# A change to a kernel

A Trainium2 kernel in raw Bass. Each change is traced through the code before it is run; then its result is given, and at the end why.

## The inputs

From the reference program:

~~~python
D_MODEL = 1024
BATCH = 1
SEQ = 256
DEPTH = 2
N_MIXERS = 2
A_HEADS = 8
A_HEAD_DIM = D_MODEL // A_HEADS
MOBA_BLOCK = 256
MOBA_TOPK = 3
MOBA_QCHUNK = 64
R_HEADS = 4
R_QK_DIM = D_MODEL // R_HEADS
R_V_DIM = 2 * D_MODEL // R_HEADS
R_CHUNK = 128
D_FF = 4 * D_MODEL
ROPE_THETA = 10000.0
EPS = 1e-6
NEG = -1e30
N_A = (DEPTH + 1) // 2
N_R = DEPTH // 2
kernel_name = "moba_retention_hybrid_trunk"
_drawn_inputs = setup_inputs
def setup_inputs(seed: int = 0) -> dict:
    key = jax.random.key(seed)
    ks = jax.random.split(key, 12)
    f32 = jnp.float32
    D = D_MODEL
    return {
        "x": jax.random.normal(ks[0], (BATCH, SEQ, D), f32),
        "norm_mix_g": 1.0 + 0.05 * jax.random.normal(ks[1], (DEPTH, D), f32),
        "norm_mlp_g": 1.0 + 0.05 * jax.random.normal(ks[2], (DEPTH, D), f32),
        "a_w_qkv": jax.random.normal(ks[3], (N_A, D, 3 * D), f32) * D ** -0.5,
        "a_q_gain": 1.0 + 0.05 * jax.random.normal(ks[4], (N_A, A_HEAD_DIM), f32),
        "a_k_gain": 1.0 + 0.05 * jax.random.normal(ks[5], (N_A, A_HEAD_DIM), f32),
        "a_w_o": jax.random.normal(ks[6], (N_A, D, D), f32) * D ** -0.5,
        "r_w_in": jax.random.normal(ks[7], (N_R, D, 6 * D), f32) * D ** -0.5,
        "r_w_out": jax.random.normal(ks[8], (N_R, 2 * D, D), f32) * (2 * D) ** -0.5,
        "mlp_w1": jax.random.normal(ks[9], (DEPTH, D, D_FF), f32) * D ** -0.5,
        "mlp_w2": jax.random.normal(ks[10], (DEPTH, D_FF, D), f32) * D_FF ** -0.5,
    }
def setup_inputs(seed=0):
    import zlib
    import numpy as np
    out = dict(_drawn_inputs(seed))
    spreads = {}
    factors = {'a_q_gain': 4.726, 'a_k_gain': 4.112}
    for name, (base, spread) in spreads.items():
        noise = np.random.default_rng([zlib.crc32(name.encode()), seed]).standard_normal(out[name].shape)
        drawn = base * np.exp(spread * noise) if base else spread * noise
        out[name] = __import__('jax').numpy.asarray(drawn.astype(out[name].dtype))
    for name, factor in factors.items():
        out[name] = (out[name] * factor).astype(out[name].dtype)
    return out
~~~

## The kernel

This version passes the check below. Parts that the changes do not touch are left out, as marked.

~~~python
from contextlib import ExitStack, contextmanager
import numpy as np
import concourse.bass as bass
from concourse import mybir
F32 = mybir.dt.float32
F32R = mybir.dt.float32r
BF16 = mybir.dt.bfloat16
ACT = mybir.ActivationFunctionType
ALU = mybir.AluOpType
AX = mybir.AxisListType.X
P = 128
SEQ = 256
D = 1024
FF = 4096
TT = SEQ // P
KD = D // P
KF = FF // P
HA = 8
HR = 4
DK = D // HR
DV = 2 * D // HR
THETA = 10000.0
EPS = 1e-6
NEG = -1e30
RING = 4
AHEAD = RING - 1
CH = 2048
NC = 512
MC = 256
C_QKV = 0
C_WO = C_QKV + 12
C_W1 = [C_WO + 4, 80]
C_W2 = [C_W1[0] + 16, 96]
C_QK = C_W2[0] + 16
C_VG = C_QK + 8
C_WOUT = C_VG + 16
CHUNKS = 112
B_QKV = 0
B_WO = 12
B_W1 = [16, 88]
B_W2 = [48, 120]
B_QK = 52
B_VG = 68
B_WOUT = 84
CROSS_W1 = [0, 24]
CROSS_QK = 16
TOK_WO = 6
TOK_VG = 10
TOK_WOUT = 18
TOK_W2 = [8, 20]
BANK_O = [3, 0]
GAIN = [0, 2, 1, 3]
WO_ORDER = [(0, 0), (1, 0), (0, 1), (1, 1)]
WOUT_ORDER = [(0, 0), (0, 1), (0, 2), (1, 0), (1, 1), (1, 2), (0, 3), (1, 3)]
QKV_ORDER = [0, 2, 1, 3, 4, 5]
SLOTS = 4 * 6 + 4
def attention_schedule():
    at = [[] for _ in range(SLOTS)]
    for k in range(0, SLOTS, 2):
        at[k].append(("high", k // 2 + AHEAD))
        at[LOW_AT.get(k + 1, k + 1)].append(("low", k // 2 + AHEAD))
    for b in range(4):
        for t in range(TT):
            p = 2 * b + t
            at[4 * b + 3 + t] += [("rope", p), ("raw", p)]
            at[4 * b + 4 + t].append(("left", p))
            at[max(4 * b + 4 + t, FACTORS_AT + 1)].append(("var", p))
            at[4 * b + 6 + t].append(("T", p))
    at[SQUARE_AT].append(("square", 0))
    at[FACTORS_AT].append(("factors", 0))
    for i in range(4):
        at[V_AT[i]].append(("v", i))
    for h in range(HA):
        at[S_AT[h]] += [("S", h), ("E", h)]
        at[S_AT[h] + 1].append(("N", h))
        at[P_AT[h]].append(("P", h))
        at[A_AT[h]].append(("A", h))
        at[O_AT[h]].append(("O", h))
    early = ["N", "rope", "high", "low", "v", "raw", "left", "square", "factors", "var", "T", "A", "P", "S", "E"]
    late = ["N", "A", "S", "v", "high", "O", "P", "E", "low"]
    for k in range(SLOTS):
        first_to_last = early if k < LATE else late
        at[k].sort(key=lambda what: (first_to_last.index(what[0]), what[1]))
    return at
SQUARE_AT = 1
FACTORS_AT = 5
S_AT = [12, 13, 15, 17, 20, 21, 22, 23]
P_AT = [14, 15, 17, 19, 22, 23, 24, 25]
A_AT = [20, 21, 21, 22, 24, 25, 26, 26]
O_AT = A_AT
V_AT = [19, 20, 23, 23]
LOW_AT = {17: 18}
LATE = 20
SCHEDULE = attention_schedule()
SQUARES_BEFORE = sum(what == "raw" for k in range(SQUARE_AT + 1) for what, _ in SCHEDULE[k])
PARTS = 3
class Ticks:
    def __init__(self, sem):
        self.sem, self.n, self.shift = sem, 0, 0
    def mark(self, instruction):
        instruction.then_inc(self.sem, 1)
        self.n += 1
        return self.n + self.shift
    def now(self):
        return self.n + self.shift
def program(nc, x_in, tables, a_w_qkv, a_w_o, r_w_in, r_w_out, mlp_w1, mlp_w2,
            out):
    rope_a, rope_r, decay, causal, consts_src, xT_src = tables
    with ExitStack() as ctx:
        def sb(name, shape, dt=F32):
            return ctx.enter_context(nc.sbuf_tensor(name, shape, dt))
        def sem(name):
            return ctx.enter_context(nc.semaphore(name))
        raw = sb("raw", [P, RING, CH])
# ... lines 115 to 131 left out
        nrm = sb("nrm", [P, 8, TT])
# ... lines 133 to 138 left out
        def at(name, offset, shape, dt=F32):
            return nc.alloc_sbuf_tensor_at(name, shape, dt, offset=arena_at + offset)
        KB = 1024
# ... lines 142 to 147 left out
        xT_in = at("xT_in", 24 * KB, [P, KD, SEQ])
# ... lines 149 to 163 left out
        acc = ctx.enter_context(nc.psum_tensor("acc", [P, 4, 512], F32))
        scr = ctx.enter_context(nc.psum_tensor("scr", [P, 4, 512], F32))
# ... lines 166 to 169 left out
        zeros_ready = sem("zeros_ready")
        table_loaded = sem("table_loaded")
        consts_in = sem("consts_in")
        xT_in_ready = [sem(f"xT_in_ready{n}") for n in range(2)]
        tables_in = sem("tables_in")
        mask_in = sem("mask_in")
        tables_r_in = sem("tables_r_in")
# ... lines 177 to 188 left out
        pl = Ticks(sem("pool_step"))
# ... lines 190 to 193 left out
        var_ready = sem("var_ready")
        pow_ready = sem("pow_ready")
        tables_g_ready = sem("tables_g_ready")
# ... lines 197 to 200 left out
        k_scaled = sem("k_scaled")
# ... lines 202 to 231 left out
        def token_chunks(w):
            return w.rearrange("(kg kt p) (n c) -> n kg p kt c", kt=4, p=P, c=NC)
        def feature_chunks(w):
            return w.rearrange("(kt p) (m c) -> m p kt c", p=P, c=MC)
# ... lines 236 to 239 left out
        def tok_view(ring, s):
            return ring[:, s, :].rearrange("p (kt c) -> p kt c", c=NC)
        def feat_view(ring, s):
            return ring[:, s, :].rearrange("p (kt c) -> p kt c", c=MC)
        block = ctx.enter_context(nc.Block())
        @block.sync
        def _(sp):
            def load(g, s, view, src):
                sp.wait_ge(lo_ready, 4 * g + (s + 1))
                sp.dma_start(view(raw, s), src).then_inc(raw_ready[s], 16)
            def load_w1(layer):
                with sp.Fori(0, 4) as i:
                    for s in range(RING):
                        load(i + C_W1[layer] // 4, s, feat_view, w1_w[layer][i * 4 + s])
            def load_w2(layer):
                with sp.Fori(0, 2) as n:
                    for kg in range(8):
                        load(n * 2 + (C_W2[layer] // 4 + kg // 4), kg % 4, tok_view,
                             w2_w[layer][n, kg])
            xv = x_in[0].rearrange("(t p) d -> p t d", p=P)
            def load_qkv(c):
                load(c // 4, c % 4, tok_view, qkv_w[QKV_ORDER[c // 2], c % 2])
            def load_xT(n):
                sp.dma_start(xT_in[:, 4 * n:4 * n + 4, :], xT_src[n]).then_inc(xT_in_ready[n], 16)
            def load_parts(c):
                for kt in range(4):
                    sp.dma_start(tok_view(raw, c)[:, kt, :],
                                 qkv_w[QKV_ORDER[c // 2], c % 2][:, kt, :]).then_inc(part_in[c][kt], 16)
            load_xT(0)
            load_parts(0)
            load_xT(1)
            load_parts(1)
            load_parts(2)
            sp.dma_start(rope_in[:], rope_a).then_inc(tables_in, 16)
            load_qkv(3)
            sp.dma_start(x[:], xv).then_inc(x_in_ready, 16)
            load_qkv(4)
            load_qkv(5)
            sp.dma_start(mask[:], causal).then_inc(mask_in, 16)
            for c in range(6, 12):
                load_qkv(c)
            for s, (n, kg) in enumerate(WO_ORDER):
                load(C_WO // 4, s, tok_view, wo_w[n, kg])
# ... lines 283 to 295 left out
            for n, t in ((0, 0), (0, 1), (1, 0)):
                sp.wait_ge(x_ready, 4 * 3 + 2 * n + t + 1)
                sp.dma_start(ov[:, t, n * NC:(n + 1) * NC],
                             x[:, t, n * NC:(n + 1) * NC]).then_inc(out_done, 16)
            for q in range(2):
                columns = slice(NC + q * SEQ, NC + (q + 1) * SEQ)
                sp.wait_ge(out_quarter_ready, q + 1)
                sp.dma_start(ov[:, 1, columns], x[:, 1, columns]).then_inc(out_done, 16)
            sp.wait_ge(out_done, 16 * 5)
        @block.gpsimd
        def _(pool):
            half_set = pl.mark(nc.gpsimd.memset(half[:], -0.5))
            pool.wait_ge(pl.sem, half_set)
            pool.wait_ge(tables_in, 16)
            for i in range(2):
                for t in range(TT):
                    for part in range(2):
                        pl.mark(nc.gpsimd.tensor_tensor(rope_g[:, i, t, part, :], rope_t[:, t, part, :],
                                                        gains[:, i, :], ALU.mult))
            npow = 0
            def power(dst, src, n):
                nonlocal npow
                npow += 1
                pool.wait_ge(var_ready, npow)
                nc.gpsimd.tensor_tensor(dst, src, half[:, 0:n], ALU.pow).then_inc(pow_ready, 1)
            def norm_power():
                power(nrm[:, 1, :], nrm[:, 0, :], TT)
            pool.wait_ge(pl.sem, pl.now())
            pool.sem_inc(tables_g_ready, 1)
            norm_power()
            for p_i in range(8):
                j, t = p_i // 2, p_i % 2
                ss = head_sums[:, p_i, :]
                if j % 2 == 0:
                    at_q = 24 + 8 * t + 4 * (j // 2)
                    power(small[:, at_q:at_q + 4], ss, 4)
                else:
                    pw = small[:, 8 + 4 * t:12 + 4 * t]
                    power(pw, ss, 4)
                    r4 = rot[:, t, :].rearrange("p (h d) -> p h d", d=P)
                    pool.wait_ge(pow_ready, npow)
                    pool.wait_ge(rot_sum_ready, p_i + 1)
                    nc.gpsimd.tensor_tensor(r4, r4, pw.unsqueeze(2).broadcast_to([P, 4, P]),
                                            ALU.mult).then_inc(k_scaled, 1)
            pool.wait_ge(oT_ready, HA)
            pool.dma_start(rope_r_sb[:], rope_r).then_inc(tables_r_in, 16)
            pool.dma_start(decay_sb[:], decay).then_inc(tables_r_in, 16)
            def mlp(layer):
                norm_power()
# ... lines 345 to 350 left out
        def _(pe):
            pe.sem_inc(used, RING)
            def chunk_in(g, s):
                pe.wait_ge(lo_ready, 4 * g + (s + 1 + RING))
            def three(dst, a_hi, a_lo, b_hi, b_lo, first, last):
                nc.tensor.matmul(dst, a_hi, b_hi, start=first, stop=False)
                nc.tensor.matmul(dst, a_hi, b_lo, start=False, stop=False)
                return nc.tensor.matmul(dst, a_lo, b_hi, start=False, stop=last)
            def token_chunk(c_g, s, first, last, k0, bank0, slot, lhs, after=lambda t: None,
                            close_second=False):
                parts = isinstance(c_g, int) and c_g == 0 and s < PARTS
# ... lines 362 to 384 left out
            def last_chunk(c_g, s, k0, lhs):
# ... lines 386 to 390 left out
                for q in range(2):
# ... lines 392 to 396 left out
                    m.then_inc(last_columns_ready, 1)
            def token_form(g0, s0, n_chunks, bank0, slot, lhs, before=lambda kg: None,
                           between=lambda kg: None, to_end=False):
                for kg in range(n_chunks):
                    if to_end and kg == n_chunks - 1:
                        last_chunk(g0 + (s0 + kg) // RING, (s0 + kg) % RING, 4 * kg, lhs)
                        continue
                    before(kg)
                    token_chunk(g0 + (s0 + kg) // RING, (s0 + kg) % RING, kg == 0,
                                kg == n_chunks - 1, 4 * kg, bank0, slot, lhs,
                                close_second=to_end and kg == n_chunks - 2)
                    between(kg)
            def wide_feature_form(g, s, bank0, hT_need=None):
# ... lines 410 to 421 left out
                m.then_inc(used, 1)
            def transpose_x(norm, kts):
                for t in range(TT):
                    for kt in kts:
                        if t == 0:
                            pe.wait_ge(hT_ready, 8 * norm + kt + 1)
                        pe.wait_ge(x_ready, 4 * (norm - 1) + 2 * (kt // 4) + t + 1)
                        m = nc.tensor.transpose(scr[:, kt % 4, t * P:(t + 1) * P],
                                                x[:, t, kt * P:(kt + 1) * P], ident)
                        if t == 1:
                            m.then_inc(xT_ready, 1)
            def early_x(norm):
                return lambda kg: transpose_x(norm, range(4)) if kg == 0 else None
            hT = (hT_hi, hT_lo)
            pe.wait_ge(zeros_ready, 1)
            for _ in range(6):
                nc.tensor.matmul(acc[:, 3, 0:SEQ], sT[:, 0:P], sT[:, 0:SEQ], start=True, stop=True)
            pe.wait_ge(consts_in, 16)
            def transpose_rot(p_i):
                if p_i // 2 % 2 == 0:
                    pe.wait_ge(rot_sum_ready, p_i + 1)
                else:
                    pe.wait_ge(k_scaled, 2 * (p_i // 4) + p_i % 2 + 1)
                if p_i >= 1:
                    pe.wait_ge(qkT_ready, p_i)
                for h in range(4):
                    m = nc.tensor.transpose(scr[:, 0, h * P:(h + 1) * P],
                                            rot[:, p_i % 2, h * P:(h + 1) * P], ident)
                m.then_inc(rotT_ready, 1)
            def scores(h):
                pe.wait_ge(qkT_ready, 4 + 4 * (h // 4))
                if h >= 1:
                    pe.wait_ge(m_ready, h)
                nc.tensor.matmul(scr[:, 2, 0:P], qkT[:, 0, h, 0:P], qkT[:, 1, h, 0:P],
                                 start=True, stop=True)
                nc.tensor.matmul(scr[:, 2, P:384], qkT[:, 0, h, P:SEQ], qkT[:, 1, h, :],
                                 start=True, stop=True).then_inc(s_ready, 1)
            def transpose_p(h):
                pe.wait_ge(p_ready, h + 1)
                if h >= 1:
                    pe.wait_ge(pT_ready, h)
                b = scr[:, 1, :]
                p = probs[:, h % 3, :]
                nc.tensor.transpose(b[:, 0:P], p[:, 0:P], ident)
                nc.tensor.transpose(b[:, P:2 * P], p[:, P:2 * P], ident)
                nc.tensor.transpose(b[:, 2 * P:384], p[:, 2 * P:384], ident).then_inc(pTp_ready, 1)
            def attend(h):
                pe.wait_ge(v_ready, 2 + 2 * (h // 4))
                pe.wait_ge(pT_ready, h + 1)
                if h == 1:
                    pe.wait_ge(qkT_ready, 8)
                if h >= 2:
                    pe.wait_ge(oT_ready, h - 1)
                bank = scr[:, BANK_O[h % 2], :]
                nc.tensor.matmul(bank[:, 0:SEQ], v_att[:, 0, h * P:(h + 1) * P], pT[:, h % 4, 0:SEQ],
                                 start=True, stop=False)
                nc.tensor.matmul(bank[:, P:SEQ], v_att[:, 1, h * P:(h + 1) * P],
                                 pT[:, h % 4, SEQ:384], start=False, stop=True).then_inc(o_ready, 1)
            def behind(k):
                for what, i in SCHEDULE[k]:
                    if what == "T":
                        transpose_rot(i)
                    elif what == "S":
                        scores(i)
                    elif what == "P":
                        transpose_p(i)
                    elif what == "A":
                        attend(i)
# ... lines 490 to 518 left out
            def z_transposes(h, t):
                pe.wait_ge(z_ready, h * 2 + (t + 1))
                pe.wait_ge(zT_ready, h * 2 + (t + 1))
                for a in range(4):
                    m = nc.tensor.transpose(scr[:, 3, a * P:(a + 1) * P],
                                            sg[:, t, a * P:(a + 1) * P], ident)
                m.then_inc(zTp_ready, 1)
            def head(h, first):
# ... lines 527 to 545 left out
                def decayed(dst, columns, t, first_term, last_term):
                    return three(dst, sT_hi[:, columns], sT_lo[:, columns], v_hi[:, t, :], v_lo[:, t, :],
                                 first_term, last_term)
                decayed(scr[:, 1, :], slice(0, P), 0, True, True).then_inc(y_ready, 1)
                decayed(scr[:, 2, :], slice(P, SEQ), 0, True, False)
                decayed(scr[:, 2, :], slice(SEQ, 384), 1, False, True).then_inc(y_ready, 1)
            head(0, True)
            with pe.Fori(1, HR) as h:
# ... lines 554 to 563 left out
        def _(act):
            def split(g, s):
                act.wait_ge(raw_ready[s], g * 16 + (16 if s >= PARTS else 0))
                act.wait_ge(used, 4 * g + (s + 1))
                nc.scalar.activation(hi[:, s, :], raw[:, s, :], ACT.Copy).then_inc(hi_ready, 1)
            def split_ahead(g, s):
                split(g + (s + AHEAD) // RING, (s + AHEAD) % RING)
            def norm_hi(norm, kts):
                for kt in kts:
                    act.wait_ge(xT_ready, 8 * (norm - 1) + kt + 1)
                    nc.scalar.activation(hT_hi[:, kt, :], scr[:, kt % 4, 0:SEQ], ACT.Copy,
                                         scale=gcol[:, GAIN[norm], kt:kt + 1]).then_inc(hT_hi_ready, 1)
            def norm_squares(norm):
                if norm == 0:
                    act.wait_ge(x_in_ready, 16)
                    if SQUARES_BEFORE:
                        act.wait_ge(squares_qk, 4 * SQUARES_BEFORE)
                    act.wait_ge(table_loaded, 1)
                for t in range(TT):
                    for n in range(2):
                        if norm + t + n > 0:
                            act.wait_ge(ssq_ready, 4 * norm + 2 * t + n)
                        nc.scalar.activation(junk[:], x[:, t, n * NC:(n + 1) * NC], ACT.Square,
                                             accum_out=ssq[:, t, n:n + 1]).then_inc(ssq_ready, 1)
            def first_hi(kts):
                for kt in kts:
                    act.wait_ge(xT_in_ready[kt // 4], 16)
                    nc.scalar.activation(hT_hi[:, kt, :], xT_in[:, kt, :], ACT.Copy,
                                         scale=gcol[:, GAIN[0], kt:kt + 1]).then_inc(hT_hi_ready, 1)
            def part_hi(c):
                for kt in range(4):
                    act.wait_ge(part_in[c][kt], 16)
                    nc.scalar.activation(tok_view(hi, c)[:, kt, :], tok_view(raw, c)[:, kt, :], ACT.Copy
                                         ).then_inc(part_hi_ready if kt < 3 else hi_ready, 1)
            act.dma_start(consts[:], consts_src).then_inc(consts_in, 16)
            act.wait_ge(zeros_ready, 1)
            nc.scalar.activation(junk[:, 0:1], sT[:, 0:1], ACT.Copy).then_inc(table_loaded, 1)
            act.wait_ge(consts_in, 16)
            first_hi(range(4))
            part_hi(0)
            first_hi(range(4, KD))
            part_hi(1)
            part_hi(2)
            def head_squares(p_i):
                j, t = p_i // 2, p_i % 2
                act.wait_ge(rope_read, p_i + 1)
                if p_i >= 1:
                    act.wait_ge(squares_qk, 4 * p_i)
                if p_i == SQUARES_BEFORE:
                    act.wait_ge(ssq_ready, 4)
                for h in range(4):
                    nc.scalar.activation(junk[:, h * P:(h + 1) * P], acc[:, p_i % 4, h * P:(h + 1) * P],
                                         ACT.Square, accum_out=head_sums[:, p_i, h:h + 1]
                                         ).then_inc(squares_qk, 1)
            def v_copy(i):
                j, t = 4 + i // 2, i % 2
                if t == 0:
                    act.wait_ge(tok0_ready, j + 1)
                else:
                    act.wait_ge(used, 2 * j + 2 + RING)
                if i == 0:
                    act.wait_ge(r_ready, 1)
                nc.scalar.activation(v_att[:, t, i // 2 * 512:(i // 2 + 1) * 512], acc[:, i, :], ACT.Copy,
                                     scale=nrm[:, 1, t:t + 1]).then_inc(v_ready, 1)
            def store_qkT(p_i):
                j, t = p_i // 2, p_i % 2
                act.wait_ge(rotT_ready, p_i + 1)
                nc.scalar.copy(qkT[:, j % 2, 4 * (j // 2):4 * (j // 2) + 4, t * P:(t + 1) * P],
                               scr[:, 0, :].rearrange("p (h t) -> p h t", t=P)
                               ).then_inc(qkT_ready, 1)
            def exponentials(h):
                act.wait_ge(m_ready, h + 1)
                for t, (a, b) in enumerate(((0, P), (P, 384))):
                    nc.scalar.activation(probs[:, h % 3, a:b], probs[:, h % 3, a:b], ACT.Exp,
                                         bias=small[:, 48 + 2 * (h % 4) + t:49 + 2 * (h % 4) + t],
                                         scale=small[:, 24 + 8 * t + h:25 + 8 * t + h],
                                         accum_out=small[:, 56 + 2 * (h % 4) + t:57 + 2 * (h % 4) + t]
                                         ).then_inc(e_ready, 1)
            def store_pT(h):
                act.wait_ge(pTp_ready, h + 1)
                if h >= 4:
                    act.wait_ge(o_ready, h - 3)
                nc.scalar.copy(pT[:, h % 4, :], scr[:, 1, 0:384]).then_inc(pT_ready, 1)
            def head_hi(h):
                act.wait_ge(o_ready, h + 1)
                nc.scalar.activation(oT_hi[:, h, :], scr[:, BANK_O[h % 2], 0:SEQ], ACT.Copy).then_inc(oT_hi_ready, 1)
# ... lines 650 to 707 left out
            def store_zT(h, t):
                act.wait_ge(zTp_ready, h * 2 + (t + 1))
                nc.scalar.activation(zT_hi[:, bass.ds(h * 4, 4), t * P:(t + 1) * P],
                                     scr[:, 3, :].rearrange("p (a t) -> p a t", t=P),
                                     ACT.Copy).then_inc(zT_hi_ready, 1)
            def head(h, first):
# ... lines 714 to 737 left out
                for t in range(TT):
# ... lines 739 to 742 left out
                    nc.scalar.activation(sg[:, t, :], acc[:, 2 + t, :], ACT.Silu,
                                         scale=nrm[:, 1, t:t + 1]).then_inc(sg_ready, 1)
                for t in range(TT):
                    act.wait_ge(y_ready, h * 2 + (t + 1))
# ... lines 747 to 763 left out
        def _(dve):
# ... lines 765 to 769 left out
            def split(g, s):
                dve.wait_ge(hi_ready, 4 * g + (s + 1))
                nc.vector.tensor_tensor(lo[:, s, :], raw[:, s, :], hi[:, s, :].bitcast(F32),
                                        ALU.subtract).then_inc(lo_ready, 1)
            def split_ahead(g, s):
                split(g + (s + AHEAD) // RING, (s + AHEAD) % RING)
            def norm_lo(norm, kts):
                for kt in kts:
                    dve.wait_ge(hT_hi_ready, 8 * norm + kt + 1)
                    nc.vector.scalar_tensor_tensor(hT_lo[:, kt, :], scr[:, kt % 4, 0:SEQ],
                                                   gcol[:, GAIN[norm], kt:kt + 1],
                                                   hT_hi[:, kt, :].bitcast(F32), ALU.mult,
                                                   ALU.subtract).then_inc(hT_ready, 1)
            def own(instruction):
                dve.wait_ge(dv.sem, dv.mark(instruction))
            npow = 0
            def power_done():
                nonlocal npow
                npow += 1
                dve.wait_ge(pow_ready, npow)
            def norm_factors(norm):
                dve.wait_ge(ssq_ready, 4 * norm + 4)
                own(nc.vector.tensor_tensor(nrm[:, 0, :], ssq[:, :, 0], ssq[:, :, 1], ALU.add))
                nc.vector.tensor_scalar(nrm[:, 0, :], nrm[:, 0, :], 1.0 / D, EPS, ALU.mult,
                                        ALU.add).then_inc(var_ready, 1)
                power_done()
                own(nc.vector.tensor_tensor(nrm[:, 2, :], nrm[:, 1, :], nrm[:, 1, :], ALU.mult))
                nc.vector.tensor_scalar(nrm[:, 4, :], nrm[:, 2, :], 1.0 / DV, None,
                                        ALU.mult).then_inc(r_ready, 1)
                dve.wait_ge(r_ready, norm + 1)
            def first_lo(kts):
                dve.wait_ge(consts_in, 16)
                for kt in kts:
                    dve.wait_ge(hT_hi_ready, kt + 1)
                    nc.vector.scalar_tensor_tensor(hT_lo[:, kt, :], xT_in[:, kt, :],
                                                   gcol[:, GAIN[0], kt:kt + 1],
                                                   hT_hi[:, kt, :].bitcast(F32), ALU.mult,
                                                   ALU.subtract).then_inc(hT_ready, 1)
            def part_lo(c):
                for kt in range(4):
                    if kt < 3:
                        dve.wait_ge(part_hi_ready, 3 * c + kt + 1)
                    else:
                        dve.wait_ge(hi_ready, c + 1)
                    nc.vector.tensor_tensor(tok_view(lo, c)[:, kt, :], tok_view(raw, c)[:, kt, :],
                                            tok_view(hi, c)[:, kt, :].bitcast(F32), ALU.subtract
                                            ).then_inc(part_lo_ready if kt < 3 else lo_ready, 1)
            def first_factors():
                norm_factors(0)
                own(nc.vector.tensor_scalar(nrm[:, 5, :], nrm[:, 0, :], EPS, None, ALU.mult))
                own(nc.vector.tensor_scalar(nrm[:, 6, :], nrm[:, 0, :], EPS * P, None, ALU.mult))
            nc.vector.memset(sT[:], 0.0).then_inc(zeros_ready, 1)
            first_lo(range(4))
            part_lo(0)
            first_lo(range(4, KD))
            part_lo(1)
            part_lo(2)
            def rope(p_i):
                j, t = p_i // 2, p_i % 2
                raw4 = acc[:, p_i % 4, :].rearrange("p (h d) -> p h d", d=P)
                cos, sin = [rope_g[:, j % 2, t, part, :].unsqueeze(1).broadcast_to([P, 4, P])
                            for part in range(2)]
                u4 = stage_b[:, t, :].rearrange("p (h d) -> p h d", d=P)
                r4 = rot[:, t, :].rearrange("p (h d) -> p h d", d=P)
                if t == 0:
                    dve.wait_ge(tok0_ready, j + 1)
                else:
                    dve.wait_ge(used, 2 * j + 2 + RING)
                if p_i == 0:
                    dve.wait_ge(tables_g_ready, 1)
                if p_i >= 2:
                    dve.wait_ge(rotT_ready, p_i - 1)
                sin_done = dv.mark(nc.vector.tensor_tensor(u4, raw4, sin, ALU.mult))
                nc.vector.tensor_tensor(r4, raw4, cos, ALU.mult).then_inc(rope_read, 1)
                dve.wait_ge(dv.sem, sin_done)
                dve.wait_ge(rope_read, p_i + 1)
                ur = stage_b[:, t, :].rearrange("p (h o d) -> p h o d", o=2, d=64)[:, :, ::-1, :]
                rr = rot[:, t, :].rearrange("p (h o d) -> p h o d", o=2, d=64)
                nc.vector.tensor_tensor(rr, rr, ur, ALU.add).then_inc(rot_sum_ready, 1)
            def head_left(p_i):
                dve.wait_ge(squares_qk, 4 * p_i + 4)
                dve.sem_inc(acc_free, 1)
            def head_variance(p_i):
                j, t = p_i // 2, p_i % 2
                ss = head_sums[:, p_i, :]
                dve.wait_ge(squares_qk, 4 * p_i + 4)
                if j % 2 == 0:
                    i = nc.vector.tensor_scalar(ss, ss, nrm[:, 6, t:t + 1], None, ALU.add)
                else:
                    i = nc.vector.tensor_scalar(ss, ss, 1.0 / P, nrm[:, 5, t:t + 1], ALU.mult, ALU.add)
                i.then_inc(var_ready, 1)
            def v_left(i):
                dve.wait_ge(v_ready, i + 1)
                dve.sem_inc(acc_free, 1)
            def masked(h):
                dve.wait_ge(s_ready, h + 1)
                if h == 0:
                    dve.wait_ge(mask_in, 16)
                dve.wait_ge(pow_ready, 1 + 4 * (h // 4) + 2)
                if h >= 3:
                    dve.wait_ge(pTp_ready, h - 2)
                mx = small[:, 40 + 2 * (h % 4):42 + 2 * (h % 4)]
                for t, (a, b) in enumerate(((0, P), (P, 384))):
                    dv.mark(nc.vector.tensor_tensor_reduce(
                        out=probs[:, h % 3, a:b], in0=scr[:, 2, a:b], in1=mask[:, a:b], scale=1.0,
                        scalar=-3e38, op0=ALU.add, op1=ALU.max, accum_out=mx[:, t:t + 1]))
                dve.wait_ge(dv.sem, dv.now())
                fq = small[:, 24:40].rearrange("p (t h) -> p t h", t=2)[:, :, h]
                nc.vector.scalar_tensor_tensor(small[:, 48 + 2 * (h % 4):50 + 2 * (h % 4)], mx, -1.0, fq,
                                               ALU.mult, ALU.mult).then_inc(m_ready, 1)
            def normalised(h):
                dve.wait_ge(e_ready, 2 * h + 2)
                rs = small[:, 56 + 2 * (h % 4):58 + 2 * (h % 4)]
                own(nc.vector.reciprocal(rs, rs))
                for t, (a, b) in enumerate(((0, P), (P, 384))):
                    i = nc.vector.tensor_scalar(probs[:, h % 3, a:b], probs[:, h % 3, a:b],
                                                rs[:, t:t + 1], None, ALU.mult)
                i.then_inc(p_ready, 1)
            def head_lo(h):
                dve.wait_ge(oT_hi_ready, h + 1)
                nc.vector.tensor_tensor(oT_lo[:, h, :], scr[:, BANK_O[h % 2], 0:SEQ], oT_hi[:, h, :].bitcast(F32),
                                        ALU.subtract).then_inc(oT_ready, 1)
            for k in range(SLOTS):
                for what, i in SCHEDULE[k]:
# ... lines 894 to 898 left out
                        head_left(i)
                    elif what == "factors":
                        first_factors()
                    elif what == "var":
                        head_variance(i)
                    elif what == "v":
                        v_left(i)
# ... lines 906 to 908 left out
                        normalised(i)
                    elif what == "O":
                        head_lo(i)
            npow += 8
            def update_x(stage, n, c_last, slot, n_tok, scale=None, tiles=range(TT)):
                for t in tiles:
                    if t == 0:
                        dve.wait_ge(tok0_ready, n_tok + 1)
                    else:
                        dve.wait_ge(used, c_last + 1 + RING)
                    xs = x[:, t, n * NC:(n + 1) * NC]
                    if scale is None:
                        i = nc.vector.tensor_tensor(xs, acc[:, slot + t, :], xs, ALU.add)
                    else:
                        i = nc.vector.scalar_tensor_tensor(xs, acc[:, slot + t, :], nrm[:, 2, t:t + 1],
                                                           xs, ALU.mult, ALU.add)
                    i.then_inc(x_ready, 1)
                    dve.wait_ge(x_ready, 4 * stage + 2 * n + t + 1)
                    dve.sem_inc(acc_free, 1)
# ... lines 928 to 933 left out
            norm_lo(1, range(4, KD))
            def mlp(layer, norm):
                norm_factors(norm)
                split_ahead(C_W1[layer] // 4, 0)
                with dve.Fori(0, 4) as i:
                    for s in range(4):
# ... lines 940 to 943 left out
                        dve.wait_ge(cross_ready, cross)
                        nc.vector.tensor_tensor(sq, pair, sq, ALU.add).then_inc(dv.sem, 1)
                        dve.wait_ge(dv.sem, i * 4 + (dv.n + s + 1))
                        dve.sem_inc(acc_free, 2)
                        nc.vector.scalar_tensor_tensor(sq, sq, 0.0, sq, ALU.max,
                                                       ALU.mult).then_inc(sq_ready, 1)
                        split(i + (C_W1[layer] // 4 + 1), s)
                        k = bass.ds(i * 8 + 2 * s, 2)
# ... lines 952 to 966 left out
            def last_update():
                xs = x[:, 1, NC:2 * NC]
                dve.wait_ge(used, C_W2[1] + 8 + 6 + 1 + RING)
                own(nc.vector.scalar_tensor_tensor(xs, acc[:, 3, :], nrm[:, 2, 1:2], xs, ALU.mult, ALU.add))
                update_x(3, 1, None, 2, TOK_W2[1] + 1, scale=2, tiles=[0])
                for q in range(2):
                    xq = x[:, 1, NC + q * SEQ:NC + (q + 1) * SEQ]
                    dve.wait_ge(last_columns_ready, q + 1)
                    nc.vector.scalar_tensor_tensor(xq, scr[:, q, 0:SEQ], nrm[:, 2, 1:2], xq, ALU.mult,
                                                   ALU.add).then_inc(out_quarter_ready, 1)
# ... lines 977 to 998 left out
            def z_lo(h, t):
                dve.wait_ge(zT_hi_ready, h * 2 + (t + 1))
                k = bass.ds(h * 4, 4)
                nc.vector.tensor_tensor(zT_lo[:, k, t * P:(t + 1) * P],
                                        scr[:, 3, :].rearrange("p (a t) -> p a t", t=P),
                                        zT_hi[:, k, t * P:(t + 1) * P].bitcast(F32),
                                        ALU.subtract).then_inc(zT_ready, 1)
            def head(h, first):
# ... lines 1007 to 1036 left out
                for t in range(TT):
                    nc.vector.scalar_tensor_tensor(sg[:, t, :], scr[:, 1 + t, :], small[:, 22 + t:23 + t],
                                                   sg[:, t, :], ALU.mult, ALU.mult).then_inc(z_ready, 1)
            def own_r(instruction, h, k):
                instruction.then_inc(dv.sem, 1)
                dve.wait_ge(dv.sem, h * 2 + (dv.n + k + 1))
# ... lines 1043 to 1062 left out
    def angles(width):
        h = width // 2
        inv = (f(THETA) ** (-np.arange(h, dtype=f) / f(h))).astype(f)
        a = (pos[:, None] * inv[None, :]).astype(f).astype(np.float64)
        return np.cos(a), np.sin(a)
# ... lines 1068 to 1079 left out
    low = np.where(k <= q, 0.0, NEG)
    mask = np.concatenate([low, np.zeros((P, P)), low], 1)
    return [rope_a, np.ascontiguousarray(rope_r), decay.astype(f), mask.astype(f), np.eye(P, dtype=f)]
def laid_out(rope_a, ident, x, norm_mix_g, norm_mlp_g, a_q_gain, a_k_gain):
    gains = np.concatenate([norm_mix_g, norm_mlp_g]).reshape(4, KD, P).transpose(2, 0, 1)
    consts = np.concatenate([ident, gains.reshape(P, 4 * KD)], 1)
    xT = x[0].T.reshape(2, 4, P, SEQ).transpose(0, 2, 1, 3)
    head_gains = [np.broadcast_to(g.reshape(1, P), (P, P)) for g in (a_q_gain, a_k_gain)]
    rope_in = np.concatenate([rope_a.reshape(P, 4 * P), *head_gains], 1)
    return np.ascontiguousarray(rope_in), np.ascontiguousarray(consts), np.ascontiguousarray(xT)
_INS = ["x", "a_w_qkv", "a_w_o", "r_w_in",
        "r_w_out", "mlp_w1", "mlp_w2"]
def kernel(**inputs):
# ... lines 1093 to 1098 left out
    rope_in, consts, xT = laid_out(rope_a, ident, *[np.asarray(inputs[k]) for k in (
        "x", "norm_mix_g", "norm_mlp_g", "a_q_gain", "a_k_gain")])
# ... lines 1101 to 1103 left out
    for n, a in named.items():
        arrays[f"in_{n}"] = a
        aps[n] = nc.dram_tensor(f"in_{n}", a.shape, mybir.dt.from_np(a.dtype), kind="ExternalInput").ap()
    out = nc.dram_tensor("out_x", (1, SEQ, D), F32, kind="ExternalOutput").ap()
# ... lines 1108 to 1110 left out
~~~

## The check

Each version is built for the chip and then run in the instruction-level simulator with its race detector on. The run must end, and the outputs must be finite and agree with the reference within bounds. A version can fail by a data race, a semaphore race, a deadlock, NaN or inf, wrong values, a read of memory that it has not written, or a refusal by the build. The simulator fills memory that was never written with NaN and refuses most reads of bytes that still belong to an earlier tile.

## Change 1, to the kernel above

~~~diff
--- before.py
+++ after.py
@@ -64,7 +64,7 @@
             p = 2 * b + t
             at[4 * b + 3 + t] += [("rope", p), ("raw", p)]
             at[4 * b + 4 + t].append(("left", p))
-            at[max(4 * b + 4 + t, FACTORS_AT + 1)].append(("var", p))
+            at[VAR_AT[p]].append(("var", p))
             at[4 * b + 6 + t].append(("T", p))
     at[SQUARE_AT].append(("square", 0))
     at[FACTORS_AT].append(("factors", 0))
@@ -76,23 +76,35 @@
         at[P_AT[h]].append(("P", h))
         at[A_AT[h]].append(("A", h))
         at[O_AT[h]].append(("O", h))
-    early = ["N", "rope", "high", "low", "v", "raw", "left", "square", "factors", "var", "T", "A", "P", "S", "E"]
+    at[KEYS_AT].append(("keys", 0))
+    at[SCALES_AT].append(("scales", 0))
+    first = ["T", "factors", "square", "high", "var", "keys", "rope", "low", "raw", "left"]
+    early = ["N", "scales", "rope", "high", "low", "v", "raw", "left", "var", "T", "A", "P", "S", "E"]
     late = ["N", "A", "S", "v", "high", "O", "P", "E", "low"]
     for k in range(SLOTS):
-        first_to_last = early if k < LATE else late
-        at[k].sort(key=lambda what: (first_to_last.index(what[0]), what[1]))
+        first_to_last = first if k < EARLY else early if k < LATE else late
+        at[k].sort(key=lambda what: (first_to_last.index(what[0]), VAR_ORDER.index(what[1]) if what[0] == "var"
+                                     else what[1]))
     return at
-SQUARE_AT = 1
-FACTORS_AT = 5
+VAR_AT = [9, 9, 8, 9, 12, 13, 16, 17]
+VAR_ORDER = [2, 3, 0, 1, 4, 5, 6, 7]
+SQUARE_AT = 7
+FACTORS_AT = 8
+KEYS_AT = 9
+SCALES_AT = 14
 S_AT = [12, 13, 15, 17, 20, 21, 22, 23]
 P_AT = [14, 15, 17, 19, 22, 23, 24, 25]
 A_AT = [20, 21, 21, 22, 24, 25, 26, 26]
 O_AT = A_AT
 V_AT = [19, 20, 23, 23]
-LOW_AT = {17: 18}
+LOW_AT = {1: 3, 3: 4, 17: 18}
+EARLY = 10
 LATE = 20
 SCHEDULE = attention_schedule()
-SQUARES_BEFORE = sum(what == "raw" for k in range(SQUARE_AT + 1) for what, _ in SCHEDULE[k])
+SQUARES_BEFORE = sum(what == "raw" for k in range(SQUARE_AT) for what, _ in SCHEDULE[k])
+POWER_NO = [VAR_ORDER.index(p) + 2 if VAR_ORDER.index(p) >= 4 else VAR_ORDER.index(p) + 1 for p in range(8)]
+NORM_POWER_NO = 5
+XT_PIECES = [range(0, 1), range(1, 2), range(2, 4), range(4, KD)]
 PARTS = 3
 class Ticks:
     def __init__(self, sem):
@@ -170,7 +182,7 @@
         zeros_ready = sem("zeros_ready")
         table_loaded = sem("table_loaded")
         consts_in = sem("consts_in")
-        xT_in_ready = [sem(f"xT_in_ready{n}") for n in range(2)]
+        xT_in_ready = [sem(f"xT_in_ready{n}") for n in range(4)]
         tables_in = sem("tables_in")
         mask_in = sem("mask_in")
         tables_r_in = sem("tables_r_in")
@@ -260,23 +272,26 @@
             def load_qkv(c):
                 load(c // 4, c % 4, tok_view, qkv_w[QKV_ORDER[c // 2], c % 2])
             def load_xT(n):
-                sp.dma_start(xT_in[:, 4 * n:4 * n + 4, :], xT_src[n]).then_inc(xT_in_ready[n], 16)
-            def load_parts(c):
-                for kt in range(4):
+                kts = slice(XT_PIECES[n].start, XT_PIECES[n].stop)
+                sp.dma_start(xT_in[:, kts, :], xT_src[:, kts, :]).then_inc(xT_in_ready[n], 16)
+            def load_parts(c, kts=range(4)):
+                for kt in kts:
                     sp.dma_start(tok_view(raw, c)[:, kt, :],
                                  qkv_w[QKV_ORDER[c // 2], c % 2][:, kt, :]).then_inc(part_in[c][kt], 16)
-            load_xT(0)
-            load_parts(0)
+            load_parts(0, [0])
             load_xT(1)
+            load_parts(0, [1])
+            load_xT(2)
+            load_parts(0, [2, 3])
+            load_xT(3)
             load_parts(1)
             load_parts(2)
             sp.dma_start(rope_in[:], rope_a).then_inc(tables_in, 16)
-            load_qkv(3)
+            for c in range(3, 7):
+                load_qkv(c)
             sp.dma_start(x[:], xv).then_inc(x_in_ready, 16)
-            load_qkv(4)
-            load_qkv(5)
             sp.dma_start(mask[:], causal).then_inc(mask_in, 16)
-            for c in range(6, 12):
+            for c in range(7, 12):
                 load_qkv(c)
             for s, (n, kg) in enumerate(WO_ORDER):
                 load(C_WO // 4, s, tok_view, wo_w[n, kg])
@@ -312,6 +327,8 @@
                     for part in range(2):
                         pl.mark(nc.gpsimd.tensor_tensor(rope_g[:, i, t, part, :], rope_t[:, t, part, :],
                                                         gains[:, i, :], ALU.mult))
+                pool.wait_ge(pl.sem, pl.now())
+                pool.sem_inc(tables_g_ready, 1)
             npow = 0
             def power(dst, src, n):
                 nonlocal npow
@@ -320,10 +337,7 @@
                 nc.gpsimd.tensor_tensor(dst, src, half[:, 0:n], ALU.pow).then_inc(pow_ready, 1)
             def norm_power():
                 power(nrm[:, 1, :], nrm[:, 0, :], TT)
-            pool.wait_ge(pl.sem, pl.now())
-            pool.sem_inc(tables_g_ready, 1)
-            norm_power()
-            for p_i in range(8):
+            def head_power(p_i):
                 j, t = p_i // 2, p_i % 2
                 ss = head_sums[:, p_i, :]
                 if j % 2 == 0:
@@ -337,6 +351,11 @@
                     pool.wait_ge(rot_sum_ready, p_i + 1)
                     nc.gpsimd.tensor_tensor(r4, r4, pw.unsqueeze(2).broadcast_to([P, 4, P]),
                                             ALU.mult).then_inc(k_scaled, 1)
+            for p_i in VAR_ORDER[:4]:
+                head_power(p_i)
+            norm_power()
+            for p_i in VAR_ORDER[4:]:
+                head_power(p_i)
             pool.wait_ge(oT_ready, HA)
             pool.dma_start(rope_r_sb[:], rope_r).then_inc(tables_r_in, 16)
             pool.dma_start(decay_sb[:], decay).then_inc(tables_r_in, 16)
@@ -434,7 +453,7 @@
                 return lambda kg: transpose_x(norm, range(4)) if kg == 0 else None
             hT = (hT_hi, hT_lo)
             pe.wait_ge(zeros_ready, 1)
-            for _ in range(6):
+            for _ in range(4):
                 nc.tensor.matmul(acc[:, 3, 0:SEQ], sT[:, 0:P], sT[:, 0:SEQ], start=True, stop=True)
             pe.wait_ge(consts_in, 16)
             def transpose_rot(p_i):
@@ -585,23 +604,28 @@
                             act.wait_ge(ssq_ready, 4 * norm + 2 * t + n)
                         nc.scalar.activation(junk[:], x[:, t, n * NC:(n + 1) * NC], ACT.Square,
                                              accum_out=ssq[:, t, n:n + 1]).then_inc(ssq_ready, 1)
-            def first_hi(kts):
-                for kt in kts:
-                    act.wait_ge(xT_in_ready[kt // 4], 16)
+            def first_hi(n):
+                for kt in XT_PIECES[n]:
+                    act.wait_ge(xT_in_ready[n], 16)
                     nc.scalar.activation(hT_hi[:, kt, :], xT_in[:, kt, :], ACT.Copy,
                                          scale=gcol[:, GAIN[0], kt:kt + 1]).then_inc(hT_hi_ready, 1)
-            def part_hi(c):
-                for kt in range(4):
+            def part_hi(c, kts=range(4)):
+                for kt in kts:
                     act.wait_ge(part_in[c][kt], 16)
                     nc.scalar.activation(tok_view(hi, c)[:, kt, :], tok_view(raw, c)[:, kt, :], ACT.Copy
                                          ).then_inc(part_hi_ready if kt < 3 else hi_ready, 1)
             act.dma_start(consts[:], consts_src).then_inc(consts_in, 16)
+            act.dma_start(xT_in[:, 0:1, :], xT_src[:, 0:1, :]).then_inc(xT_in_ready[0], 16)
             act.wait_ge(zeros_ready, 1)
             nc.scalar.activation(junk[:, 0:1], sT[:, 0:1], ACT.Copy).then_inc(table_loaded, 1)
             act.wait_ge(consts_in, 16)
-            first_hi(range(4))
-            part_hi(0)
-            first_hi(range(4, KD))
+            first_hi(0)
+            part_hi(0, [0])
+            first_hi(1)
+            part_hi(0, [1])
+            first_hi(2)
+            part_hi(0, [2, 3])
+            first_hi(3)
             part_hi(1)
             part_hi(2)
             def head_squares(p_i):
@@ -787,26 +811,28 @@
                 nonlocal npow
                 npow += 1
                 dve.wait_ge(pow_ready, npow)
-            def norm_factors(norm):
+            def norm_variance(norm):
                 dve.wait_ge(ssq_ready, 4 * norm + 4)
                 own(nc.vector.tensor_tensor(nrm[:, 0, :], ssq[:, :, 0], ssq[:, :, 1], ALU.add))
-                nc.vector.tensor_scalar(nrm[:, 0, :], nrm[:, 0, :], 1.0 / D, EPS, ALU.mult,
-                                        ALU.add).then_inc(var_ready, 1)
-                power_done()
+                return nc.vector.tensor_scalar(nrm[:, 0, :], nrm[:, 0, :], 1.0 / D, EPS, ALU.mult, ALU.add)
+            def norm_scales(norm):
                 own(nc.vector.tensor_tensor(nrm[:, 2, :], nrm[:, 1, :], nrm[:, 1, :], ALU.mult))
                 nc.vector.tensor_scalar(nrm[:, 4, :], nrm[:, 2, :], 1.0 / DV, None,
                                         ALU.mult).then_inc(r_ready, 1)
                 dve.wait_ge(r_ready, norm + 1)
+            def norm_factors(norm):
+                norm_variance(norm).then_inc(var_ready, 1)
+                power_done()
+                norm_scales(norm)
             def first_lo(kts):
-                dve.wait_ge(consts_in, 16)
                 for kt in kts:
                     dve.wait_ge(hT_hi_ready, kt + 1)
                     nc.vector.scalar_tensor_tensor(hT_lo[:, kt, :], xT_in[:, kt, :],
                                                    gcol[:, GAIN[0], kt:kt + 1],
                                                    hT_hi[:, kt, :].bitcast(F32), ALU.mult,
                                                    ALU.subtract).then_inc(hT_ready, 1)
-            def part_lo(c):
-                for kt in range(4):
+            def part_lo(c, kts=range(4)):
+                for kt in kts:
                     if kt < 3:
                         dve.wait_ge(part_hi_ready, 3 * c + kt + 1)
                     else:
@@ -815,14 +841,15 @@
                                             tok_view(hi, c)[:, kt, :].bitcast(F32), ALU.subtract
                                             ).then_inc(part_lo_ready if kt < 3 else lo_ready, 1)
             def first_factors():
-                norm_factors(0)
+                own(norm_variance(0))
                 own(nc.vector.tensor_scalar(nrm[:, 5, :], nrm[:, 0, :], EPS, None, ALU.mult))
                 own(nc.vector.tensor_scalar(nrm[:, 6, :], nrm[:, 0, :], EPS * P, None, ALU.mult))
             nc.vector.memset(sT[:], 0.0).then_inc(zeros_ready, 1)
-            first_lo(range(4))
-            part_lo(0)
-            first_lo(range(4, KD))
-            part_lo(1)
+            dve.wait_ge(consts_in, 16)
+            for c in range(2):
+                for kt in range(4):
+                    first_lo([4 * c + kt])
+                    part_lo(c, [kt])
             part_lo(2)
             def rope(p_i):
                 j, t = p_i // 2, p_i % 2
@@ -837,6 +864,8 @@
                     dve.wait_ge(used, 2 * j + 2 + RING)
                 if p_i == 0:
                     dve.wait_ge(tables_g_ready, 1)
+                if p_i == 2:
+                    dve.wait_ge(tables_g_ready, 2)
                 if p_i >= 2:
                     dve.wait_ge(rotT_ready, p_i - 1)
                 sin_done = dv.mark(nc.vector.tensor_tensor(u4, raw4, sin, ALU.mult))
@@ -865,7 +894,7 @@
                 dve.wait_ge(s_ready, h + 1)
                 if h == 0:
                     dve.wait_ge(mask_in, 16)
-                dve.wait_ge(pow_ready, 1 + 4 * (h // 4) + 2)
+                dve.wait_ge(pow_ready, POWER_NO[4 * (h // 4) + 1])
                 if h >= 3:
                     dve.wait_ge(pTp_ready, h - 2)
                 mx = small[:, 40 + 2 * (h % 4):42 + 2 * (h % 4)]
@@ -899,6 +928,12 @@
                         head_left(i)
                     elif what == "factors":
                         first_factors()
+                    elif what == "keys":
+                        dve.sem_inc(var_ready, 1)
+                        dve.wait_ge(k_scaled, 2)
+                    elif what == "scales":
+                        dve.wait_ge(pow_ready, NORM_POWER_NO)
+                        norm_scales(0)
                     elif what == "var":
                         head_variance(i)
                     elif what == "v":
@@ -909,7 +944,7 @@
                         normalised(i)
                     elif what == "O":
                         head_lo(i)
-            npow += 8
+            npow += 9
             def update_x(stage, n, c_last, slot, n_tok, scale=None, tiles=range(TT)):
                 for t in tiles:
                     if t == 0:
@@ -1083,7 +1118,7 @@
 def laid_out(rope_a, ident, x, norm_mix_g, norm_mlp_g, a_q_gain, a_k_gain):
     gains = np.concatenate([norm_mix_g, norm_mlp_g]).reshape(4, KD, P).transpose(2, 0, 1)
     consts = np.concatenate([ident, gains.reshape(P, 4 * KD)], 1)
-    xT = x[0].T.reshape(2, 4, P, SEQ).transpose(0, 2, 1, 3)
+    xT = x[0].T.reshape(KD, P, SEQ).transpose(1, 0, 2)
     head_gains = [np.broadcast_to(g.reshape(1, P), (P, P)) for g in (a_q_gain, a_k_gain)]
     rope_in = np.concatenate([rope_a.reshape(P, 4 * P), *head_gains], 1)
     return np.ascontiguousarray(rope_in), np.ascontiguousarray(consts), np.ascontiguousarray(xT)
~~~

### Trace

1. Hunks, in order.
- `VAR_AT`, `VAR_ORDER`, `SQUARE_AT=7`, `FACTORS_AT=8`, `KEYS_AT=9`, `SCALES_AT=14`, `LOW_AT`, and a third order `first` for slots below 10.
- `SQUARES_BEFORE`, `POWER_NO`, `NORM_POWER_NO`, `XT_PIECES`.
- Four `xT_in_ready` semaphores; `xT_in` loaded in pieces, piece 0 from the Activation queue; `x` loaded after chunk 6.
- Pool: `tables_g_ready` raised twice; powers in the order 2, 3, 0, 1, norm, 4 to 7.
- PE: four warm-up matmuls into `acc` bank 3 instead of six.
- ACT and DVE prologue interleaved by piece.
- `norm_factors` split into variance and scales; new events `keys` and `scales`; `masked` waits by `POWER_NO`; `npow += 9`; host layout of `xT`.

2. Does every sort key exist? Slots 0 to 9 hold high, low, rope, raw, left, T, square, factors, var and keys, all in `first`. Slots 10 to 19 add scales, v, S, E, N, P; `scales` is in `early`. The last var and left are at slot 17 and the last T at 19, below `LATE=20`. No key is missing.

3. xT pieces. `XT_PIECES` covers kt 0, 1, 2-3 and 4-7. ACT loads `xT_in[:, 0:1, :]` on semaphore 0, and SP loads 1, 2, 3. Each semaphore receives one DMA of 16, and `first_hi(n)` waits for 16 on its own one. `laid_out` now gives `[P, KD, SEQ]`, so `xT_src[:, kts, :]` matches the destination. The handing over of the array is left out. Element kt, p of the host array is feature kt*128+p, as before.

4. Prologue counts. ACT emits hT_hi 0, part 0, hT_hi 1, part 1, hT_hi 2, 3, parts 2, 3, then hT_hi 4 to 7, and parts of chunks 1 and 2. DVE waits `hT_hi_ready` kt+1, then `part_hi_ready` 3c+kt+1, or `hi_ready` c+1 for kt=3. ACT waits for nothing of DVE here, so there is no cycle. `dve.wait_ge(consts_in, 16)` moved out of `first_lo` but still stands before its first call.

5. Can the rearranged loads starve? `load(1, 2)` for chunk 6 waits `lo_ready` 7, which is chunk 2's lo given the initial RING offset implied by the formula. That is done in the prologue by `part_lo(2)`. `x` follows without any further wait. Chunk 7 waits 8, chunk 3's lo, which DVE now does at slot 3 after rope 0. Rope 0 needs chunks 0 and 1 only. PE needs chunk 3 at slots 6 and 7. Chunk 4's lo is at slot 4, long before slot 8. No starvation.

6. Squares. `raw` stands at slots 3, 4, 7, 8, so slots below 7 hold two: `SQUARES_BEFORE=2`. At slot 7 `first` gives T1, square, raw 2. `norm_squares(0)` waits `squares_qk` 8 before it reuses `junk`; `head_squares(2)` then waits `ssq_ready` 4. The sharing of `junk` is ordered both ways.

7. Rope tables. Pool raises `tables_g_ready` to 1 after i=0 and to 2 after i=1, each behind `pool.wait_ge(pl.sem, pl.now())`. Ropes 0 and 1 read `rope_g[:, 0]`, and rope 2 is the first to read index 1, behind the wait for 2. Closed.

8. Does slot 8 to 9 deadlock? DVE slot 8: factors waits ssq 4 (ACT slot 7), var 2 waits squares 12 (raw 2, slot 7, needing `rope_read` 3 from DVE slot 7), then rope 3 waits `rotT_ready` 2, from PE slot 7. DVE slot 9: var 3 waits squares 16, from ACT raw 3 at slot 8, which needs `rope_read` 4 from rope 3. Then var 0, var 1, then keys waits `k_scaled` 2. Pool scales 2 and 3 with `rot_sum_ready` 3 and 4, both raised. T2 on PE at slot 10 needs `k_scaled` 1. All advance.

9. Power numbers. `POWER_NO` = [3, 4, 1, 2, 6, 7, 8, 9] and norm is 5. Masks of heads 0 to 3 read the q factors written by powers 3 and 4 and wait 4; heads 4 to 7 wait 7. `scales` waits 5 before reading `nrm[:, 1, :]`. The former total was one norm plus eight, and now `npow += 9`. `v_copy(0)` waits `r_ready` 1, raised at slot 14. These agree.

10. Now who raises `var_ready`, and how? Pool's waits are 1, 2, 3, 4 for variances 2, 3, 0, 1, and 5 for the norm. The first four come from `i.then_inc(var_ready, 1)`, on completion of the `tensor_scalar` in `head_variance`. The fifth comes from `dve.sem_inc(var_ready, 1)` in keys, a plain semaphore operation. The norm variance itself is safe: `own(norm_variance(0))` waited for it at slot 8.

11. What orders the fifth after the fourth? Slot 9 on DVE runs, in order: the wait for squares, `tensor_scalar` for 3, for 0, for 1, then at once `dve.sem_inc(var_ready, 1)`. `keys` directly follows `var` in `first`, so no DVE wait stands between the `tensor_scalar` for 1 and the increment. The wait on `k_scaled` comes after the increment and says nothing about variance 1. The Trainium skill's PSUM page (Engine vs sequencer instructions) states that a sequencer-only semaphore operation waits only for prior instructions to be dispatched, and can fire while the engine works.

12. Follow it with numbers. Variances 2, 3 and 0 complete: `var_ready` is 3. Variance 1 is dispatched, still in flight, and keys raises the count to 4. Pool's wait for power 4, `pool.wait_ge(var_ready, npow)` with npow=4, is now met by keys instead of variance 1. Pool may read `head_sums[:, 1, :]` while DVE rewrites it in place. With variance 0 also in flight, even the wait for 3 can be met wrongly. Pool's longer work on powers 1 and 2 probably hides the values, but no semaphore makes it so: `k_scaled` is Pool's own output, and power 2 depends only on variance 3.

13. Does the surrounding code order such a `sem_inc` otherwise? `update_x` puts `dve.wait_ge(x_ready, ...)` before `dve.sem_inc(acc_free, 1)`, and Pool waits on `pl.sem` before `tables_g_ready`. In keys that wait is missing for `head_variance(1)`. The other mixed-source semaphore printed, `used`, has its `pe.sem_inc` first, before any matmul, where nothing is in flight.

14. Remaining places. `rot[:, 0]` is rewritten by rope 4 at slot 11 behind `rotT_ready` 3, after k_scale 2. Fewer warm-up matmuls change only the clock. Later norms call `norm_factors`, whose variance carries its `then_inc` and whose `power_done` continues from 9. Nothing else fails there.

15. Weighing. Everything counts out except `var_ready` at slot 9, where Pool's wait for 4 can be met by either of two increments that nothing orders. A semaphore race is the forecast, ahead of the data race on `head_sums` that it would allow. A pass remains possible if the simulator orders a DVE `sem_inc` behind the preceding completions.

Verdict before the run: it fails with a semaphore race (chance of passing: 36 in 100).

### Result

The version failed with a semaphore race.

~~~text
SemaphoreRace: Pool (I-539) waits for semaphore $145 var_ready >= 2, which can be met by DVE (I-4521) (incremented it to 2) and also by DVE (I-4526) (incremented it to 5): on hardware the wait may pass after either.
~~~

## Trying a fix

Steps 11 to 13 found this. In the message, I-4521 is the variance of index 3, which Pool's wait for 2 counts; I-4526 is the increment in `keys`, to 5. The repair must order `keys` after all four variance increments, hence a wait for 4.

~~~diff
--- before.py
+++ after.py
@@ -930,4 +930,5 @@
                         first_factors()
                     elif what == "keys":
+                        dve.wait_ge(var_ready, NORM_POWER_NO - 1)
                         dve.sem_inc(var_ready, 1)
                         dve.wait_ge(k_scaled, 2)
~~~

The sequencer now holds the fifth increment until the four variance increments have landed, so it is ordered after everything that Pool's waits for 1 to 4 count. Those four precede the wait on DVE and need nothing from `keys`, so no cycle arises, and no count changes. The two `tables_g_ready` increments already have such a wait. The remaining risk is a fault that this race hid, chiefly in left-out lines that the new order of events touches. Chance of passing: 83 in 100.

The patched version passed the check.

The run confirms that the patched version passes the check; it was not run on a chip. The added wait cures the fault: the fifth increment now follows the four completions on which Pool's waits for 1 to 4 rest. The try's word "must" is too strict: ordering the increment in `keys` after Pool's waits for 1 to 4 would also have been safe. DVE now stands at `keys` until variances 0 and 1 have landed too, where it otherwise waited for `k_scaled` alone. The event and its order stay.

## Why change 1 failed

An increment that a `wait_ge` does not count is safe when ordered after that wait or after the increments it counted; the one in `keys` was neither for Pool's waits for 2, 3 and 4. The Trainium skill's PSUM page gives the ground: a sequencer-only increment waits for dispatch, not completion. So a chip is exposed too: Pool could read `head_sums[:, 3, :]` before the rewrite. In its printed lines the original kernel raises `var_ready` only by `then_inc` on compute instructions.

The trace in hindsight. The forecast was right. Steps 10 and 11 decided it.

Step 15 is too narrow where it says "Everything counts out except `var_ready` at slot 9, where Pool's wait for 4 can be met": the waits for 2, 3 and 4 are all exposed, and the message names 2. Step 12 reached 3 and 4 but left variance 3 complete, so it missed the earliest wait. Step 13 likewise finds the wait missing only "for `head_variance(1)`"; it is missing for 3 and 0 as well.

The result settles step 15's doubt whether the checker orders a DVE `sem_inc` behind earlier completions: it does not. The data race on `head_sums` that step 12 names has the same root, and the patched version closes both with one wait. Step 4's "ACT waits for nothing of DVE here" overlooks `act.wait_ge(zeros_ready, 1)`, which waits for DVE's memset of `sT`. That memset stands before every wait in DVE's printed prologue, so the finding of no cycle holds. Step 5's slots for chunk 3 on PE rest on left-out lines.

To carry over. When one semaphore is raised both by `then_inc` on compute instructions and by a plain `sem_inc`, check for each lower wait that the `sem_inc` is ordered after that wait or after the completions that it counts. On the same engine, a wait on the last of those completions before the `sem_inc` is one way to get this. Test every lower wait value still pending, not only the last.
